# A change to a kernel

A Trainium2 kernel in raw Bass. Each change is traced through the code before it is run; then its result is given, and at the end why.

## The inputs

From the reference program:

~~~python
D_MODEL = 2048
BATCH = 1
SEQ = 256
DEPTH = 1
CHUNK = 64
MEM_LEN = 256
MIX = D_MODEL
EPS = 1e-6
NEG = -1e30
MLA_HEADS = 6
MLA_NOPE = 128
MLA_ROPE = 64
MLA_V = 128
MLA_Q_RANK = 512
MLA_KV_RANK = 256
ROPE_THETA = 10000.0
Q_BLOCK = 128
SSM_INNER = 768
SSM_HEAD_DIM = 64
SSM_HEADS = SSM_INNER // SSM_HEAD_DIM
SSM_GROUPS = 2
SSM_STATE = 128
SSM_CONV = 4
SSM_CONV_DIM = SSM_INNER + 2 * SSM_GROUPS * SSM_STATE
SWA_HEADS = 8
SWA_KV_HEADS = 2
SWA_HEAD_DIM = 64
SWA_WINDOW = 128
SWA_WINDOW_CHUNKS = SWA_WINDOW // CHUNK
X_HEADS = 4
X_HEAD_DIM = 128
D_FF = 5632
FFN_CONV = 3
MLA_COLS = MLA_Q_RANK + MLA_KV_RANK + MLA_ROPE
SSM_COLS = SSM_INNER + SSM_CONV_DIM + SSM_HEADS
SWA_COLS = (SWA_HEADS + 2 * SWA_KV_HEADS) * SWA_HEAD_DIM
IN_COLS = MLA_COLS + SSM_COLS + SWA_COLS
OUT_COLS = MLA_HEADS * MLA_V + SSM_INNER + SWA_HEADS * SWA_HEAD_DIM
kernel_name = "hybrid_mla_ssd_swa_stream_encoder"
~~~

The reference program's inputs, by name, type and shape:

~~~text
x: float32 [1, 256, 2048]
mem: float32 [1, 256, 2048]
positions: int32 [1, 256]
norm_mix: float32 [1, 2048]
w_in: float32 [1, 2048, 3660]
mla_q_norm: float32 [1, 512]
mla_w_uq: float32 [1, 512, 1152]
mla_kv_norm: float32 [1, 256]
mla_w_ukv: float32 [1, 256, 1536]
mla_out_norm: float32 [1, 768]
ssm_conv_w: float32 [1, 4, 1280]
ssm_conv_b: float32 [1, 1280]
ssm_dt_bias: float32 [1, 12]
ssm_a_log: float32 [1, 12]
ssm_d: float32 [1, 12]
ssm_norm: float32 [1, 768]
swa_sinks: float32 [1, 8]
swa_out_norm: float32 [1, 512]
w_out: float32 [1, 2048, 2048]
norm_cross: float32 [1, 2048]
norm_mem: float32 [1, 2048]
cross_wq: float32 [1, 2048, 512]
cross_wkv: float32 [1, 2048, 1024]
cross_wo: float32 [1, 512, 2048]
norm_ffn: float32 [1, 2048]
ffn_w_up: float32 [1, 2048, 11264]
ffn_conv_w: float32 [1, 3, 11264]
ffn_conv_b: float32 [1, 11264]
ffn_w_down: float32 [1, 5632, 2048]
norm_final: float32 [2048]
~~~

## The kernel

This version passes the check below. Parts that the changes do not touch are left out, as marked.

~~~python
from contextlib import ExitStack
import numpy as np
import concourse.bass as bass
from concourse import mybir
F32, F32R, I32 = mybir.dt.float32, mybir.dt.float32r, mybir.dt.int32
ALU, ACT, AX = mybir.AluOpType, mybir.ActivationFunctionType, mybir.AxisListType
P = 128
T = 256
TT = T // P
D = 2048
KD = D // P
M = 256
EPS = 1e-6
# ... lines 14 to 18 left out
MLA_H, NOPE, ROPE, VD = 6, 128, 64, 128
# ... lines 20 to 23 left out
N_XK, N_XV, N_CQ, N_KRDT, N_XBC, N_QKV, N_ZA, N_U, N_ZB, N_OUT, N_WQ, N_WO, N_FFN = 0, 4, 8, 14, 15, 25, 31, 34, 38, 41, 57, 61, 65
# ... lines 25 to 58 left out
def products(n):
    extra = {N_U: 3, N_U + 1: 3, N_U + 2: 6, N_U + 3: 1}
    return n + 1 + sum(v for m, v in extra.items() if m <= n)
def packed_vectors(v):
# ... lines 63 to 66 left out
    for name in ("norm_mix", "norm_cross", "norm_ffn", "mla_q_norm", "mla_kv_norm", "mla_out_norm", "ssm_norm", "swa_out_norm",
                 "ssm_conv_b", "ssm_conv_w", "ffn_conv_w", "ffn_conv_b"):
        part = rows(v[name])
# ... lines 70 to 79 left out
        self.sem, self.n = sem, 0
class Engine:
    def __init__(self, eng):
        self.eng, self.last = eng, None
    def mark(self, ins, signal):
        ins.then_inc(signal.sem, 1)
        signal.n = signal.n + 1
        self.last = signal
    def settle(self):
        self.eng.wait_ge(self.last.sem, self.last.n)
def encoder(nc, x, mem, positions, w_in, mla_w_uq, mla_w_ukv, w_out, cross_wq, cross_wkv, cross_wo, ffn_w_up, ffn_w_down,
            norm_final, table, vectors, mem_rows, x_rows, out):
    ctx = ExitStack()
    with ctx:
        def sb(name, shape, dt=F32):
            return ctx.enter_context(nc.sbuf_tensor(name, shape, dt))
        signals = {}
        def S(name):
            if name not in signals:
                signals[name] = Signal(ctx.enter_context(nc.semaphore(name)))
            return signals[name]
# ... lines 101 to 105 left out
        ch = sb("ch", [P, 6, T], F32R)
        cl = sb("cl", [P, 6, T], F32R)
        tab = sb("tab", [P, C_ALL])
        vecs = sb("vecs", [P, V_ALL])
        small = sb("small", [P, 112])
        arena = sb("arena", [P, 20400])
        bank = [ctx.enter_context(nc.psum_tensor(f"bank{i}", [P, 512], F32)) for i in range(8)]
# ... lines 113 to 138 left out
        zT = at(4096, 6, T)
# ... lines 140 to 149 left out
        vm = at(16640, TT, MLA_H * VD)
# ... lines 151 to 156 left out
        mem_tok = (at(13568, D), at(2048, D))
# ... lines 158 to 163 left out
        hres = at(2048 + 14000, TT, D)
        hwork = at(6144, TT, D)
        hjunk = at(2048, 4, 512)
# ... lines 167 to 169 left out
        gfin = at(13568, D)
        hf_diag, hf_scale = at(12800, TT, P), at(15616, T)
        up_low = at(13056, T)
        s_ss, s_var, s_std, s_r, s_t = 0, 2, 4, 6, 8
# ... lines 174 to 176 left out
        stat = sb("stat", [P, 2, 8])
        acum_dram = nc.dram_tensor("acum_rows", (SSM_H, T), F32).ap()
        acum_all = (at(5632, 6, T), at(11520, 5, T), at(10496, 1, T))
        def acum_of(h):
# ... lines 181 to 187 stand in the diff
        last_lo_ = ux[:, 4:8, :, :].rearrange("p a t b -> p (a t b)")
        warm = at(18432, P)
        block = ctx.enter_context(nc.Block())
        @block.sync
        def _(sp):
# ... lines 193 to 206 left out
            def load_mem(q, k0, k1):
                c0, c1 = (0 if k0 == 0 else 16 + k0 * T), 16 + k1 * T
                sp.dma_start(mem_part[:, c0:c1], mem_rows[:, c0:c1]).then_inc(S(f"mem_landed{q}").sem, 16)
# ... lines 210 to 259 left out
            for h0, part in zip((0, 6, 11), acum_all):
                count = part.shape[1]
                sp.dma_start(part, acum_dram[h0:h0 + count, :].partition_broadcast(P)).then_inc(S("acum_landed").sem, 16)
# ... lines 263 to 281 left out
            for m, (g, cb) in enumerate(OUT_CHUNKS):
                raw_free(N_OUT + m)
                load(N_OUT + m, rows(w_out)[:, 4 * g:4 * g + 4, cb * 512:(cb + 1) * 512], (4, 512))
                if m == 4:
                    sp.wait_ge(S("out_done").sem, A_X)
                    for t in range(TT):
                        sp.dma_start(hres[:, t, :], x[0, t * P:(t + 1) * P, :]).then_inc(S("residual_landed").sem, 16)
# ... lines 289 to 300 left out
            sp.dma_start(gfin[:, :], norm_final.partition_broadcast(P)).then_inc(S("gfin_landed").sem, 16)
# ... lines 302 to 312 left out
            sp.dma_start(out[0, 0:P, 0:1024], hwork[:, 0, 0:1024]).then_inc(S("out_stored").sem, 16)
            sp.wait_ge(S("out_ready0").sem, 2)
            sp.dma_start(out[0, 0:P, 1024:2048], hwork[:, 0, 1024:2048]).then_inc(S("out_stored").sem, 16)
            for piece in range(2):
                cols = slice(640 * piece, 640 * piece + 640)
                sp.wait_ge(S("out_ready1").sem, piece + 1)
                sp.dma_start(out[0, P:2 * P, cols], hwork[:, 1, cols]).then_inc(S("out_stored").sem, 16)
# ... lines 320 to 323 left out
        def _(pool):
            def ssd_seg(h):
                na0, na1, ea0 = (small[:, s_cols + 12 * k + h:s_cols + 12 * k + h + 1] for k in (2, 3, 4))
# ... lines 327 to 337 left out
            pool.wait_ge(S("gained").sem, 4)
            pool.tensor_scalar(hwork[:, 0, 1024:2048], hwork[:, 0, 1024:2048], small[:, s_r:s_r + 1], None, ALU.mult).then_inc(
                S("out_ready0").sem, 2)
        @block.scalar
        def _(act):
            a = Engine(act)
            def split(n, i=None, per=GROUP):
                act.wait_ge(S(f"raw_landed{n % RING}").sem, landed_at(n, i, per))
                if i is not None or n >= RING:
                    before = products(n - RING)
                    act.wait_ge(S("products_done").sem, before if i is None else i * per + before)
                a.mark(act.copy(hi[:, n % RING, :], raw[:, n % RING, :]), S("hi_ready"))
            def last_split(n, i):
# ... lines 351 to 361 stand in the diff
                for c0, c1 in zip(edges, edges[1:]):
                    c = slice(c0, c1)
                    a.mark(act.activation(hwork[:, t, c], hwork[:, t, c], ACT.Copy, scale=small[:, s_r + t:s_r + t + 1]), S("out_ready_act"))
            def last_root(t):
                act.wait_ge(S("final_var").sem, t + 1)
                a.mark(act.activation(small[:, s_std + t:s_std + t + 1], small[:, s_var + t:s_var + t + 1], ACT.Sqrt), S("final_std"))
            def token_root(name):
                act.wait_ge(S(f"{name}_var").sem, 1)
                a.mark(act.activation(small[:, s_std:s_std + 2], small[:, s_var:s_var + 2], ACT.Sqrt), S(f"{name}_std"))
            def block_squares(name, added, cb, first):
                for t in range(TT):
                    act.wait_ge(S(added).sem, first + t)
                    if cb >= 2:
                        a.settle()
                    a.mark(act.activation(hjunk[:, (TT * cb + t) % 4, :], hres[:, t, cb * 512:(cb + 1) * 512], ACT.Square,
                                          accum_out=parts[:, t, cb:cb + 1]), S(f"{name}_parts"))
            def mixed_root(name, c0, c1):
                act.wait_ge(S(f"{name}_var").sem, 1)
                a.mark(act.activation(mixed[:, 1, c0:c1], mixed[:, 0, c0:c1], ACT.Sqrt), S(f"{name}_std"))
            def mixer_hi(name, src, n, dst_h, g_col):
                a.settle()
# ... lines 383 to 393 left out
            def x_squares(q):
                act.wait_ge(S(f"x_landed{q // 2}").sem, 16)
                a.mark(act.activation(x_sq[:, q * 1024:(q + 1) * 1024], xT[:, 4 * q:4 * q + 4, :].rearrange("p a b -> p (a b)"),
                                      ACT.Square), S("x_sq"))
            def mem_squares(t):
                act.wait_ge(S("mem_landed0a").sem, 16 + 32)
                a.mark(act.activation(mem_tok[t], mem_tok[t], ACT.Square, accum_out=small[:, s_mem + t:s_mem + t + 1]), S("mem_act"))
            def squares(name, src, sq, n):
                a.settle()
                a.mark(act.activation(sq[:, 0:n * T], src.rearrange("p a b -> p (a b)"), ACT.Square), S(f"{name}_sq"))
# ... lines 404 to 411 left out
            def attend_exp(j):
# ... lines 413 to 417 left out
                for t in range(TT):
                    c0, c1 = span(j, t)
# ... lines 420 to 439 left out
            def wait_product(n):
                act.wait_ge(S("products_done").sem, products(n))
# ... lines 442 to 476 left out
            act.wait_ge(S("products_done").sem, products(3))
# ... lines 478 to 482 left out
            for g in range(4):
                split(N_XV + g + 3) if g < 3 else None
                act.wait_ge(S("x_scaled").sem, g + 1)
                act.wait_ge(S("products_done").sem, products(N_XV + g))
# ... lines 487 to 502 left out
            act.wait_ge(S("tile_summed").sem, summed(N_CQ + 5))
            squares("cq", cq_raw[:, 0:4, :], sq_cq, 4)
            squares("ckv", cq_raw[:, 4:6, :], sq_ckv, 2)
            def conv_first(n):
# ... lines 507 to 512 left out
                a.mark(act.copy(convraw[:, n % RING, :], bank[n % 3][:, 0:T]), S("tile_taken"))
            def conv_silu(n):
                c = n - N_XBC
                act.wait_ge(S("conv_done").sem, c + 1)
                a.mark(act.activation(xbcT[:, c, :], convacc[:, n % RING, :], ACT.Silu), S("xbc_ready"))
            def take_x_tok(b):
                act.wait_ge(S("xbc_turned").sem, b + 1)
                for k in range(2):
                    a.mark(act.copy(x_tok[:, :, (2 * b + k) * P:(2 * b + k + 1) * P],
                                    bank[3 + b][:, k * T:(k + 1) * T].rearrange("p (t c) -> p t c", c=P)), S("x_tok_ready"))
            for n in range(N_XBC, N_XBC + 10):
# ... lines 524 to 534 left out
                if n == 24:
                    feature_hi("cq", cq_raw, 4, ch, V_CQ)
# ... lines 537 to 541 left out
            for n in range(N_QKV, N_QKV + 6):
# ... lines 543 to 545 left out
                if n == N_QKV + 1:
                    feature_hi("ckv", cq_raw[:, 4:6, :], 2, ch[:, 4:6, :], V_CKV)
# ... lines 548 to 551 left out
                if k == 4:
                    take_low(n, n % 3, key_tile)
                    act.wait_ge(S("pads_ready").sem, 1)
                    act.wait_ge(S("tile_summed").sem, summed(n))
                    for g in range(2):
                        for half in range(2):
                            a.mark(act.copy(swa_key[g][half][64 * half:64 * half + 64, :], key_tile[64 * g:64 * g + 64, :]), S("kr_parts"))
                else:
                    take_low(n, n % 3, swa_q[:, k, :] if k < 4 else swa_v)
            def pair_step(n):
                old, new = pair_of(n - 1), pair_of(n)
# ... lines 563 to 568 stand in the diff
                if new is not None:
                    attend_exp(2 * new)
                    if n == N_U + 2:
                        take_u(n, range(1, 2))
# ... lines 573 to 575 left out
            def take_u(n, ms=None):
                first = products(n - 1)
                dsts = {0: [qn[:, h, :] for h in range(4)], 1: [qn[:, 4, :], qn[:, 5, :], qr[:, 0, :], qr[:, 1, :]],
                        2: [qr[:, 2, :]] + [kn[:, h, :] for h in range(6)]}[n - N_U]
                act.wait_ge(S("y_taken").sem, 6)
                for m, dst in enumerate(dsts):
                    if ms is not None and m not in ms:
                        continue
                    act.wait_ge(S("products_done").sem, first + m + 1)
                    a.mark(act.copy(dst, bank[(first + m) % 3][:, 0:T]), S("tile_taken"))
            for n in range(N_ZA, N_OUT + 1):
# ... lines 587 to 595 left out
                if n == 39:
                    mixer_hi("swa", o_swa, 4, ch, V_SWA)
                if n < N_U:
                    take_low(n, z_bank(n), zT[:, n - N_ZA, :])
                elif n < N_U + 2:
                    take_u(n)
                elif n == N_U + 2:
# ... lines 603 to 611 stand in the diff
            for n in range(N_OUT + 1, N_OUT + 16):
                cb, step_ = (n - N_OUT - 4) // 3, (n - N_OUT - 4) % 3
                if n == N_OUT + 4:
                    act.wait_ge(S("products_done").sem, products(n - 1))
                    mixer_hi("ssm", yT, 6, ch, V_SSM)
                if n == N_OUT + 1:
# ... lines 618 to 620 left out
                if n == N_OUT + 1:
                    mixed_root("heads", 0, 4)
                if n == N_OUT + 2:
                    mixed_root("ssm", 4, 6)
                if n in (N_OUT + 5, N_OUT + 6):
                    mem_squares(n - N_OUT - 5)
                if n == N_OUT + 8:
                    act.wait_ge(S("mem_vec").sem, 1)
                    a.mark(act.activation(small[:, s_mem + 4:s_mem + 6], small[:, s_mem + 2:s_mem + 4], ACT.Sqrt), S("mem_act"))
# ... lines 630 to 671 left out
            def ffn_group(i, last=False):
                def at_turn(v, per):
                    return i * per + v
                def gated_hi(k):
                    act.wait_ge(S("prod_ready").sem, at_turn(k + 1 + 4, 4))
                    a.mark(act.copy(ch[:, k, :], prod[:, :]), S("gated_hi"))
                def first_tap(c):
# ... lines 679 to 685 left out
                    if v == 1:
                        act.wait_ge(S("fconv_done").sem, at_turn(2 * k + 1, 8))
                        a.mark(act.activation(sil[:, :], cacc[:, s - 1, :], ACT.Silu), S("silu_ready"))
                    elif k > 0:
                        gated_hi(k - 1)
                def low_half(c):
                    act.wait_ge(S("products_done").sem, at_turn(products(N_FFN + c), GROUP))
                    a.mark(act.copy(up_low, bank[c % 2][:, T:2 * T]), S("up_low_taken"))
# ... lines 694 to 703 left out
                    if 0 < c < 8:
                        first_tap(c - 1)
            with act.Fori(0, GROUPS - 1) as i:
                ffn_group(i)
# ... lines 708 to 719 stand in the diff
        def _(dve):
            d = Engine(dve)
            step = S("vector_step")
            def go(ins, signal=None):
                d.mark(ins, signal or step)
                d.settle()
            def split(n, i=None, per=GROUP):
                v = n + 1
                dve.wait_ge(S("hi_ready").sem, v if i is None else i * per + v)
                if i is not None or n >= RING:
                    before = products(n - RING)
                    dve.wait_ge(S("products_done").sem, before if i is None else i * per + before)
                d.mark(dve.tensor_tensor(lo[:, n % RING, :], raw[:, n % RING, :], hi[:, n % RING, :].bitcast(F32), ALU.subtract),
                       S("lo_ready"))
            def last_lo(n, i):
                dve.wait_ge(S("hi_ready").sem, i * GROUP + n + 1)
                dve.wait_ge(S("products_done").sem, i * GROUP + products(N_FFN + 7))
                d.mark(dve.tensor_tensor(last_lo_, raw[:, n % RING, :], last_hi.bitcast(F32), ALU.subtract), S("lo_ready"))
# ... lines 738 to 742 left out
            def token_var(name, sums=None):
                src = small[:, s_ss:s_ss + 2] if sums is None else sums
                go(dve.tensor_scalar(small[:, s_var:s_var + 2], src, 1.0 / D, EPS, ALU.mult, ALU.add), S(f"{name}_var"))
# ... lines 746 to 748 left out
            def token_inverse(name, last=None):
                v, sd = small[:, s_var:s_var + 2], small[:, s_std:s_std + 2]
                r, t_ = small[:, s_r:s_r + 2], small[:, s_t:s_t + 2]
                dve.wait_ge(S(f"{name}_std").sem, 1)
                go(dve.reciprocal(r, sd))
# ... lines 754 to 760 stand in the diff
            def token_lo(name, g, g_col, b):
                dve.wait_ge(S(f"{name}_hi").sem, 2 * g + 2)
                for k in (2 * g, 2 * g + 1):
                    d.mark(dve.scalar_tensor_tensor(out=ul[:, k, :], in0=bank[b][:, (k % 2) * T:(k % 2 + 1) * T],
# ... lines 765 to 787 left out
            def feature_var(name, b, tmp, dim):
                dve.wait_ge(S(f"{name}_ss").sem, 1)
                go(dve.tensor_scalar(tmp[:, 0, :], bank[b][:, 0:T], 1.0 / dim, EPS, ALU.mult, ALU.add), S(f"{name}_var"))
# ... lines 791 to 800 left out
            def attend_mask(j):
# ... lines 802 to 810 left out
                else:
                    for t in range(TT):
                        ins = dve.scalar_tensor_tensor(out=s[:, t * T:(t + 1) * T], in0=b[:, t * T:(t + 1) * T],
                                                       scalar=small[:, s_t + t:s_t + t + 1], in1=mem_scale[:, :],
                                                       op0=ALU.mult, op1=ALU.mult)
                        d.mark(ins, S("scores_taken") if t == 1 else step)
                    d.settle()
                for t in range(TT):
                    c0, c1 = span(j, t)
# ... lines 820 to 824 left out
            def attend_norm(j):
# ... lines 826 to 830 left out
                for t in range(TT):
                    c0, c1 = span(j, t)
# ... lines 833 to 839 left out
            def sum_halves(n):
# ... lines 841 to 847 left out
                dve.wait_ge(S("low_taken").sem, summed(n))
                d.mark(dve.tensor_tensor(dst, bank[b][:, 0:T], dst, ALU.add), S("tile_summed"))
# ... lines 850 to 893 left out
            for n in range(N_CQ, N_CQ + 6):
# ... lines 895 to 907 left out
                if n == N_CQ + 2:
                    rest = 2 * np.pi
                    for _ in range(4):
                        e = 2.0 ** (np.floor(np.log2(rest)) - 10)
                        part = float(np.floor(rest / e) * e)
# ... lines 913 to 943 left out
            for n in range(N_XBC, N_XBC + 10):
# ... lines 945 to 983 left out
                if n == 23:
                    dve.wait_ge(S("dt_turned").sem, 1)
                    go(dve.tensor_copy(small[:, s_cols:s_cols + 60], bank[6][:, 0:60]), S("dt_cols_ready"))
# ... lines 987 to 989 left out
                if n == 24:
                    feature_scale("ckv", cq_raw[:, 4:6, :], 2, rtmp_b)
                    for g in range(2):
                        for half in range(2):
                            ins = dve.memset(swa_key[g][half][64 - 64 * half:128 - 64 * half, :], 0.0)
                            d.mark(ins, S("pads_ready") if g and half else step)
            split(N_QKV + 2)
            feature_lo("cq", cq_raw, 4, ch, cl, V_CQ)
# ... lines 998 to 1002 left out
            def ssd_weigh(h):
                dt0, dt1 = (small[:, s_cols + 12 * k + h:s_cols + 12 * k + h + 1] for k in (0, 1))
# ... lines 1005 to 1008 left out
                d.mark(dve.scalar_tensor_tensor(out=e[:, T:T + P], in0=e[:, T:T + P], scalar=dt1, in1=cbm[:, g, T:T + P],
                                                op0=ALU.mult, op1=ALU.mult), S("ssd_weights"))
            def take_y(pair):
# ... lines 1012 to 1027 stand in the diff
                        attend_mask(j)
                if n <= N_U or n == N_ZB + 2:
                    sum_halves(n - 1)
                split(n + 2)
# ... lines 1032 to 1036 left out
                if n == N_SSD + 1:
                    feature_lo("ckv", cq_raw[:, 4:6, :], 2, ch[:, 4:6, :], cl[:, 4:6, :], V_CKV)
                if pair is not None:
                    for j in (2 * pair, 2 * pair + 1):
                        attend_norm(j)
                if n == N_ZB + 1:
                    sum_halves(n - 1)
                if N_U + 2 <= n <= N_ZB:
# ... lines 1045 to 1052 stand in the diff
                    feature_lo("swa", o_swa, 4, ch, cl, V_SWA)
                    sum_tiles("swa", sq_swa, 4, sum_swa)
            def mixed_var(name, groups, b):
                dve.wait_ge(S(f"{name}_ss").sem, len(groups))
                for c, dim in groups:
                    ins = dve.tensor_scalar(mixed[:, 0, c:c + 2], bank[b][:, c:c + 2], 1.0 / dim, EPS, ALU.mult, ALU.add)
                    d.mark(ins, step if (c, dim) != groups[-1] else S(f"{name}_var"))
                d.settle()
            def mixed_rsqrt(name, groups):
                dve.wait_ge(S(f"{name}_std").sem, 1)
                v, sd, r_, t_ = (mixed[:, k, groups[0][0]:groups[-1][0] + 2] for k in range(4))
                go(dve.reciprocal(r_, sd))
                newton(r_, v, t_)
            def add_mixed(n, pair, cb, c):
                dve.wait_ge(S("products_done").sem, products(n))
                for t in range(TT):
                    block_ = hres[:, t, cb * 512:(cb + 1) * 512]
# ... lines 1070 to 1072 left out
            dve.wait_ge(S("gate_ready").sem, 1)
            go(dve.tensor_tensor(yT[:, :, :], yT[:, :, :], zT[:, :, :], ALU.mult), S("y_gated"))
# ... lines 1075 to 1077 left out
            for n in range(N_OUT + 1, N_OUT + 16):
                cb, step_ = (n - N_OUT - 4) // 3, (n - N_OUT - 4) % 3
                if n == N_OUT + 4:
                    feature_lo("ssm", yT, 6, ch, cl, V_SSM)
                split(n + 2)
                if n == N_OUT + 1:
                    mixed_rsqrt("heads", ((0, 512), (2, 768)))
                    dve.wait_ge(S("residual_landed").sem, 32)
                    add_mixed(N_OUT, 1, 0, 0)
                    mixed_var("ssm", ((4, 768),), 1)
                if n == N_OUT + 2:
                    mixed_rsqrt("ssm", ((4, 768),))
                    add_mixed(N_OUT + 1, 2, 1, 0)
                if n == N_OUT + 3:
                    add_mixed(N_OUT + 2, 3, 2, 0)
                if n == N_OUT + 4:
                    d.settle()
                    add_mixed(N_OUT + 3, 0, 3, 0)
                if n == N_OUT + 7:
                    dve.wait_ge(S("mem_act").sem, 2)
                    go(dve.tensor_scalar(small[:, s_mem + 2:s_mem + 4], small[:, s_mem:s_mem + 2], 1.0 / D, EPS, ALU.mult, ALU.add),
                       S("mem_vec"))
                if n == N_OUT + 9:
                    v, sd, r, t_ = (small[:, s_mem + k:s_mem + k + 2] for k in (2, 4, 6, 8))
                    dve.wait_ge(S("mem_act").sem, 3)
                    go(dve.reciprocal(r, sd))
                    newton(r, v, t_)
                    for t in range(TT):
                        d.mark(dve.tensor_scalar(mem_diag[:, t, :], ident, r[:, t:t + 1], None, ALU.mult), S("mem_vec"))
                if cb >= 0 and step_ == 2:
                    if cb == 0:
                        d.settle()
# ... lines 1110 to 1116 left out
            def add_bank(b, t, cb, signal):
                d.mark(dve.tensor_tensor(hres[:, t, cb * 512:(cb + 1) * 512], hres[:, t, cb * 512:(cb + 1) * 512], bank[b][:, :],
                                         ALU.add), signal)
# ... lines 1120 to 1148 left out
            for n in range(N_WO, N_WO + 4):
# ... lines 1150 to 1157 left out
                dve.wait_ge(S("products_done").sem, products(n))
# ... lines 1159 to 1169 left out
            def ffn_group(i, first=False, last=False):
                def at_turn(v, per):
                    return i * per + v
                def filter_rest(c):
                    s, v, k = c % 4, c % 2, c // 2
                    dve.wait_ge(S("fconv_first").sem, at_turn(c + 1, 8))
                    d.settle()
# ... lines 1177 to 1184 left out
                for c in range(GROUP):
# ... lines 1186 to 1203 left out
                    if c >= 9 and not last:
                        for cb in ((c - 9,) if c < 11 else (2, 3)):
                            dve.wait_ge(S("products_done").sem, at_turn(products(N_FFN + 8 + cb), GROUP))
                            for t in range(TT):
                                add_bank(FFN_BANKS[cb] + t, t, cb, S("ffn_added"))
            def gated_lo(k, at_turn):
                dve.wait_ge(S("gated_hi").sem, at_turn(k + 1, 4))
                d.mark(dve.tensor_tensor(cl[:, k, :], prod[:, :], ch[:, k, :].bitcast(F32), ALU.subtract), S("gated_lo"))
# ... lines 1212 to 1222 left out
            for s in per:
                s.n = start[s] + per[s] * (GROUPS - 1)
            dve.wait_ge(S("gfin_landed").sem, 16)
            ffn_group(GROUPS - 1, last=True)
# ... lines 1227 to 1234 stand in the diff
                go(dve.tensor_scalar(t_, t_, -0.5, 1.5, ALU.mult, ALU.add))
                go(dve.tensor_tensor(r, r, t_, ALU.mult), S("final_r"))
            def last_scale(t, edges):
# ... lines 1238 to 1252 stand in the diff
        def _(pe):
            done = S("products_done").sem
            def ready(n, i=None, per=0):
                pe.wait_ge(S("lo_ready").sem, n + 1 if i is None else i * per + n + 1)
            def three(dst, wh, wl, xh, xl, start, stop, stationary_x=False):
                if stationary_x:
                    pe.matmul(dst, xh, wh, start=start, stop=False)
                    pe.matmul(dst, xh, wl, start=False, stop=False)
                    return pe.matmul(dst, xl, wh, start=False, stop=stop)
                pe.matmul(dst, wh, xh, start=start, stop=False)
                pe.matmul(dst, wh, xl, start=False, stop=False)
                return pe.matmul(dst, wl, xh, start=False, stop=stop)
            def tile_product(n, b, cols=P, mid=None, lo_signal=None, ks=(0, KD)):
                s = n % RING
                for k in range(*ks):
# ... lines 1268 to 1271 left out
                    last = three(bank[b][0:cols, 0:T], hi[:, s, k * P:k * P + cols], lo[:, s, k * P:k * P + cols],
# ... lines 1273 to 1291 left out
            def row_product(n, xh, xl, k0, b0, start, stop, signal=True, ks=range(4), mid=None):
                s = n % RING
                for t in range(TT):
                    if t == 1 and mid:
                        mid()
                    for k in ks:
                        last = three(bank[b0 + t][:, :], hi[:, s, k * 512:(k + 1) * 512], lo[:, s, k * 512:(k + 1) * 512],
                                     xh[:, k0 + k, t * P:(t + 1) * P], xl[:, k0 + k, t * P:(t + 1) * P],
                                     start and k == ks[0], stop and k == ks[-1], stationary_x=True)
# ... lines 1301 to 1342 left out
            def scores(j):
# ... lines 1344 to 1354 left out
                for t in range(TT):
                    c0, c1 = span(j, t)
# ... lines 1357 to 1440 left out
            for n in range(N_CQ, N_CQ + 6):
                if n >= N_CQ + 3:
                    pe.wait_ge(S("tile_summed").sem, summed(n - 3))
# ... lines 1444 to 1446 left out
            pe.wait_ge(S("tile_summed").sem, summed(N_KRDT - 3))
            tile_product(N_KRDT, N_KRDT % 3, ROPE + SSM_H)
            def w_in_tile(n, mid=None):
                if N_KRDT <= n - 3 < N_QKV:
                    pe.wait_ge(S("tile_taken").sem, TAKEN_XBC + n - 3 - N_KRDT)
                else:
                    pe.wait_ge(S("tile_summed").sem, summed(n - 3))
# ... lines 1454 to 1465 left out
            for n in range(N_XBC, N_QKV + 2):
# ... lines 1467 to 1469 left out
                if n == 23:
                    pe.wait_ge(S("dt_rows_ready").sem, 1)
                    pe.wait_ge(S("ckv_var").sem, 1)
                    for k, (row, t) in enumerate(((0, 0), (0, 1), (2, 0), (2, 1), (3, 0))):
# ... lines 1474 to 1501 left out
            def latent_tile(index, w0, wcols, k0, kn_, s):
                if index < 3:
                    pe.wait_ge(S("tile_summed").sem, summed(N_ZA + index))
                else:
                    pe.wait_ge(S("tile_taken").sem, TAKEN_U + index - 2)
                b = bank[(products(N_U - 1) + index) % 3]
                for k in range(kn_):
                    o = w0 + k * wcols
                    last = three(b[:, 0:T], hi[:, s, o:o + P], lo[:, s, o:o + P], ch[:, k0 + k, :], cl[:, k0 + k, :], k == 0, k == kn_ - 1)
                last.then_inc(done, 1)
            def latent_values(t, s):
                for b, c0, c1 in ((3 + 2 * t, 0, 512), (4 + 2 * t, 512, 768)):
                    for k in range(2):
                        o = k * MLA_H * VD
                        last = three(bank[b][:, 0:c1 - c0], hi[:, s, o + c0:o + c1], lo[:, s, o + c0:o + c1],
                                     ch[:, 4 + k, t * P:(t + 1) * P], cl[:, 4 + k, t * P:(t + 1) * P], k == 0, k == 1,
                                     stationary_x=True)
                last.then_inc(done, 1)
            for n in range(N_SSD, N_OUT):
                s = n % RING
                turn, new = pair_of(n - 1), pair_of(n)
                if n == N_PAIR:
                    pe.wait_ge(S("tile_summed").sem, summed(N_QKV + 5))
                    pe.wait_ge(S("kr_parts").sem, 2 + 4)
                    for t in range(TT):
                        last = pe.transpose(bank[7][:, t * P:(t + 1) * P], swa_v[:, t * P:(t + 1) * P], ident)
                    last.then_inc(S("v_turned").sem, 1)
                    pe.wait_ge(S("seg_ready").sem, SSM_H)
                if n == N_PAIR + 1:
# ... lines 1531 to 1537 stand in the diff
                    pe.wait_ge(S("rotated").sem, 2 + n - N_ZB)
                if new is not None:
                    both(scores, new)
                def mid():
# ... lines 1542 to 1545 left out
                if N_U <= n < N_ZB:
                    ready(n)
                if n < N_U:
                    w_in_tile(n, mid)
                elif n == N_U:
# ... lines 1551 to 1555 left out
                elif n == N_U + 1:
# ... lines 1557 to 1561 left out
                elif n == N_U + 2:
# ... lines 1563 to 1567 left out
                elif n == N_U + 3:
# ... lines 1569 to 1572 left out
                else:
                    pe.wait_ge(S("tile_taken").sem, TAKEN_U + 15 + (n - N_ZB) - 2)
# ... lines 1575 to 1578 left out
            def head_sums():
                pe.wait_ge(S("tile_summed").sem, summed(N_ZB + 2))
# ... lines 1581 to 1591 left out
            for cb in range(4):
                n = N_OUT + cb
# ... lines 1594 to 1642 left out
            row_product(N_WO, ch, cl, 0, 0, True, False, signal=False, ks=range(2))
            ready(N_WO + 1)
            pe.wait_ge(S("scores_taken").sem, A_X + 4)
            row_product(N_WO + 1, ch, cl, 0, 2, True, False, signal=False, ks=range(2))
# ... lines 1647 to 1649 left out
            for k in (0, 1):
                wh = hi[:, third % RING, k * 512:(k + 1) * 512]
                pe.matmul(bank[4][:, :], ch[:, k, 0:P], wh, start=(k == 0), stop=False)
                pe.matmul(bank[4][:, :], cl[:, k, 0:P], wh, start=False, stop=False)
            both(head_out, A_X // 2 + 1)
            ready(third)
            for k in (0, 1):
                pe.matmul(bank[4][:, :], ch[:, k, 0:P], lo[:, third % RING, k * 512:(k + 1) * 512], start=False, stop=False)
            for k in (0, 1):
                three(bank[5][:, :], hi[:, third % RING, k * 512:(k + 1) * 512], lo[:, third % RING, k * 512:(k + 1) * 512],
                      ch[:, k, P:T], cl[:, k, P:T], k == 0, False, stationary_x=True)
            pe.wait_ge(S("cross_lo").sem, 2)
            for cb in (0, 1):
                row_product(N_WO + cb, ch, cl, 0, 2 * cb, False, True, ks=range(2, 4))
            def turn_hf(cb):
                turn_block("hf", "cross_added", cb, TT * cb + TT, lambda g: g)
            for cb in (2, 3):
                ready(N_WO + cb)
                row_product(N_WO + cb, ch, cl, 0, 2 * cb, cb == 3, True, ks=range(2 if cb == 2 else 0, 4), mid=lambda: turn_hf(cb - 2))
            turn_hf(2)
            def last_blocks(i, t, cb, ks, signal):
                n = N_FFN + 8 + cb
                s = n % RING
                if t == 0:
                    ready(n, i, GROUP)
                for k in ks:
                    cols = slice(k * 512, (k + 1) * 512)
                    wh, wl = (last_hi[:, cols], last_lo_[:, cols]) if cb == 3 else (hi[:, s, cols], lo[:, s, cols])
                    last_ = three(bank[LAST_BANKS[t][cb]][:, :], wh, wl, ch[:, k, t * P:(t + 1) * P], cl[:, k, t * P:(t + 1) * P],
# ... lines 1679 to 1684 stand in the diff
                    if first and c == 0:
                        pe.wait_ge(S("hf_lo").sem, 8)
                        wide_product(N_FFN, 0, ks=(0, 8))
                        turn_hf(3)
# ... lines 1689 to 1699 left out
                if last:
                    pe.wait_ge(S("gated_lo").sem, i * 4 + 3)
                    for cb in (0, 1):
                        for t in range(TT):
                            last_blocks(i, t, cb, range(3), False)
                    pe.wait_ge(S("gated_lo").sem, i * 4 + 4)
# ... lines 1706 to 1713 stand in the diff
                    ready(N_FFN + c, i, GROUP)
                    row_product(N_FFN + c, ch, cl, 0, FFN_BANKS[c - 8], True, False, signal=False, ks=range(3))
                pe.wait_ge(S("gated_lo").sem, i * 4 + 4)
                for c in (8, 9):
                    row_product(N_FFN + c, ch, cl, 0, FFN_BANKS[c - 8], False, True, ks=range(3, 4))
                for c in (10, 11):
                    ready(N_FFN + c, i, GROUP)
                    if c == 11:
                        pe.wait_ge(S("ffn_added").sem, i * 8 + 2)
                    row_product(N_FFN + c, ch, cl, 0, FFN_BANKS[c - 8], True, True)
            ffn_group(0, True)
            with pe.Fori(1, GROUPS - 1) as i:
# ... lines 1726 to 1731 stand in the diff
TAKEN_XBC = 1
TAKEN_U = TAKEN_XBC + 10
N_SSD = 27
N_PAIR = 33
def summed(n):
    return n - N_CQ + 1 - (11 if n > N_KRDT else 0) - (4 if n >= N_ZB else 0)
def z_bank(n):
    return n % 3 if n < N_U else (n - N_ZB + 1) % 3
def hx_bank(g):
    return (4, 5, 0, 1)[g % 4]
def pair_of(n):
    if N_PAIR <= n < N_PAIR + A_MLA // 2:
        return n - N_PAIR
    if N_ZB <= n < N_OUT:
        return n - N_ZB + A_MLA // 2
# ... lines 1747 to 1756 left out
def kernel(**inputs):
# ... lines 1758 to 1774 left out
    args.append(nc.dram_tensor("out_0_dram", (1, T, D), F32, kind="ExternalOutput").ap())
# ... lines 1776 to 1778 left out
~~~

## The check

Each version is built for the chip and then run in the instruction-level simulator with its race detector on. The run must end, and the outputs must be finite and agree with the reference within bounds. A version can fail by a data race, a semaphore race, a deadlock, NaN or inf, wrong values, a read of memory that it has not written, or a refusal by the build. The simulator fills memory that was never written with NaN and refuses most reads of bytes that still belong to an earlier tile.

## Change 1, to the kernel above

~~~diff
--- before.py
+++ after.py
@@ -181,7 +181,7 @@
             return acum_all[h // 6][:, h % 6, :] if h < 11 else acum_all[2][:, 0, :]
         mem_scale = sb("mem_scale", [P, T])
         mixed = sb("mixed", [P, 4, 6])
-        parts = sb("parts", [P, TT, 4])
+        parts = sb("parts", [P, TT, 5])
         row12 = sb("row12", [SSM_H, 4])
         assert arena.shape[1] >= 18176 + 768 + 256
         last_hi = ux[:, 0:4, :, :].rearrange("p a t b -> p (a t b)")
@@ -351,11 +351,12 @@
                 act.wait_ge(S(f"raw_landed{n % RING}").sem, landed_at(n, i, GROUP))
                 act.wait_ge(S("products_done").sem, i * GROUP + products(N_FFN + 7))
                 a.mark(act.copy(last_hi, raw[:, n % RING, :]), S("hi_ready"))
-            def last_squares(t, cb):
-                act.wait_ge(S("last_added").sem, 4 * t + cb + 1)
+            def last_squares(t, piece):
+                c0, c1 = LAST_PIECES[t][piece]
+                act.wait_ge(S("last_added").sem, 4 * t + piece + 1)
                 a.settle()
-                a.mark(act.activation(hjunk[:, (4 * t + cb) % 4, :], hres[:, t, cb * 512:(cb + 1) * 512], ACT.Square,
-                                      accum_out=parts[:, t, cb:cb + 1]), S(f"final_parts{t}"))
+                a.mark(act.activation(hjunk[:, (4 * t + piece) % 4, 0:c1 - c0], hres[:, t, c0:c1], ACT.Square,
+                                      accum_out=parts[:, t, piece:piece + 1]), S(f"final_parts{t}"))
             def act_scale(t, gained, edges):
                 act.wait_ge(S("final_r").sem, t + 1)
                 act.wait_ge(S("gained").sem, gained)
@@ -563,6 +564,9 @@
                 if old is not None:
                     attend_turned(2 * old)
                     attend_turned(2 * old + 1)
+                if n == N_OUT:
+                    act.wait_ge(S("tile_summed").sem, summed(n - 1))
+                    a.mark(act.activation(zT[:, :, :], zT[:, :, :], ACT.Silu), S("gate_ready"))
                 split(n + 2)
                 if n == N_U + 2:
                     take_u(n, range(0, 1))
@@ -603,9 +607,10 @@
                     take_u(n, range(2, 7))
                 elif N_ZB <= n < N_OUT:
                     take_low(n, z_bank(n), zT[:, 3 + n - N_ZB, :])
-                if n == 40:
-                    act.wait_ge(S("tile_summed").sem, summed(n))
-                    a.mark(act.activation(zT[:, :, :], zT[:, :, :], ACT.Silu), S("gate_ready"))
+                if n == N_U + 3:
+                    for part, b, w in ((slice(0, 512), 5, 512), (slice(512, 768), 6, 256)):
+                        act.wait_ge(S("products_done").sem, products(N_U + 2) + 2)
+                        a.mark(act.copy(vm[:, 1, part], bank[b][:, 0:w]), S("vm1_ready"))
             squares("mla", o_mla, sq_mla, 6)
             act.wait_ge(S("products_done").sem, products(N_OUT - 1))
             mixer_hi("mla", o_mla, 6, uh[:, 10:16, :], V_MLA)
@@ -708,12 +713,12 @@
             ffn_group(GROUPS - 1, True)
             act.activation(small[:, 110:111], ones[:, 0:1], ACT.Sqrt)
             for t in range(TT):
-                for cb in range(4):
-                    if (t, cb) == (1, 2):
+                for piece in range(len(LAST_PIECES[t])):
+                    if (t, piece) == (1, 2):
                         act_scale(0, 2, (0, 512, 1024))
-                    last_squares(t, cb)
+                    last_squares(t, piece)
                 last_root(t)
-            act_scale(1, 8, (1280, 2048))
+            act_scale(1, 9, (1280, 2048))
             act.wait_ge(S("out_ready_act").sem, 3)
             act.dma_start(out[0, P:2 * P, 1280:2048], hwork[:, 1, 1280:2048]).then_inc(S("out_stored").sem, 16)
         @block.vector
@@ -754,7 +759,7 @@
                 newton(r, v, t_, last)
             def sum_parts(name):
                 dve.wait_ge(S(f"{name}_parts").sem, 8)
-                go(dve.tensor_reduce(small[:, s_ss:s_ss + 2], parts[:, :, :], AX.X, ALU.add))
+                go(dve.tensor_reduce(small[:, s_ss:s_ss + 2], parts[:, :, 0:4], AX.X, ALU.add))
             def diagonal(name, diag):
                 for t in range(TT):
                     d.mark(dve.tensor_scalar(diag[:, t, :], ident, small[:, s_r + t:s_r + t + 1], None, ALU.mult), S(f"{name}_diagonal"))
@@ -1012,16 +1017,16 @@
                 dve.wait_ge(S("ssd_used").sem, 2 * pair + 2)
                 d.mark(dve.scalar_tensor_tensor(out=yT[:, pair, :], in0=xbcT[:, pair, :], scalar=vecs[:, V_D + pair:V_D + pair + 1],
                                                 in1=bank[5 + pair % 2][:, 0:T], op0=ALU.mult, op1=ALU.add), S("y_taken"))
-            def take_vm(t):
-                dve.wait_ge(S("products_done").sem, products(N_U + 2) + t + 1)
-                d.mark(dve.tensor_copy(vm[:, t, 0:512], bank[3 + 2 * t][:, :]), S("vm_ready"))
-                d.mark(dve.tensor_copy(vm[:, t, 512:768], bank[4 + 2 * t][:, 0:256]), S("vm_ready"))
+            def take_vm():
+                dve.wait_ge(S("products_done").sem, products(N_U + 2) + 1)
+                d.mark(dve.tensor_copy(vm[:, 0, 0:512], bank[3][:, :]), S("vm0_ready"))
+                d.mark(dve.tensor_copy(vm[:, 0, 512:768], bank[4][:, 0:256]), S("vm0_ready"))
             for n in range(N_SSD, N_OUT + 1):
                 if n == N_PAIR:
                     dve.wait_ge(S("v_turned").sem, 1)
                     d.mark(dve.tensor_copy(v_tok[:, :, :], bank[7][:, 0:T].rearrange("p (t c) -> p t c", c=P)), S("v_tok_ready"))
                 if n == N_U + 3:
-                    take_vm(0)
+                    take_vm()
                 pair = pair_of(n)
                 if pair is not None:
                     for j in (2 * pair, 2 * pair + 1):
@@ -1045,8 +1050,6 @@
                     k = n - N_U - 2
                     dve.wait_ge(S("tile_taken").sem, TAKEN_U + 7 + k)
                     rotate(qr[:, k, :])
-                if n == N_U + 3:
-                    take_vm(1)
                 if n == N_ZB + 2:
                     sum_halves(n)
                 if n == 39:
@@ -1227,8 +1230,13 @@
             def last_rsqrt(t):
                 ss, v, sd, r, t_ = (small[:, s + t:s + t + 1] for s in (s_ss, s_var, s_std, s_r, s_t))
                 dve.wait_ge(S(f"final_parts{t}").sem, 4)
-                go(dve.tensor_reduce(ss, parts[:, t, :], AX.X, ALU.add))
-                go(dve.tensor_scalar(v, ss, 1.0 / D, EPS, ALU.mult, ALU.add), S("final_var"))
+                go(dve.tensor_reduce(ss, parts[:, t, 0:4], AX.X, ALU.add))
+                if t == 0:
+                    go(dve.tensor_scalar(v, ss, 1.0 / D, EPS, ALU.mult, ALU.add), S("final_var"))
+                else:
+                    go(dve.tensor_scalar(t_, ss, 1.0 / D, EPS, ALU.mult, ALU.add))
+                    dve.wait_ge(S(f"final_parts{t}").sem, 5)
+                    go(dve.scalar_tensor_tensor(out=v, in0=parts[:, t, 4:5], scalar=1.0 / D, in1=t_, op0=ALU.mult, op1=ALU.add), S("final_var"))
                 dve.wait_ge(S("final_std").sem, t + 1)
                 go(dve.reciprocal(r, sd))
                 go(dve.scalar_tensor_tensor(out=t_, in0=r, scalar=r, in1=v, op0=ALU.mult, op1=ALU.mult))
@@ -1238,15 +1246,21 @@
                 for c0, c1 in zip(edges, edges[1:]):
                     c = slice(c0, c1)
                     d.mark(dve.tensor_scalar(hwork[:, t, c], hwork[:, t, c], small[:, s_r + t:s_r + t + 1], None, ALU.mult), S(f"out_ready{t}"))
+            def gain_piece(t, piece):
+                c = slice(*LAST_PIECES[t][piece])
+                d.settle()
+                d.mark(dve.tensor_tensor(hwork[:, t, c], hres[:, t, c], gfin[:, c], ALU.mult), S("gained"))
             for t in range(TT):
-                for cb in range(4):
-                    dve.wait_ge(S("last_done").sem, 4 * t + cb + 1)
-                    cols = slice(cb * 512, (cb + 1) * 512)
-                    add_bank(LAST_BANKS[t][cb], t, cb, S("last_added"))
-                    d.settle()
-                    d.mark(dve.tensor_tensor(hwork[:, t, cols], hres[:, t, cols], gfin[:, cols], ALU.mult), S("gained"))
-                    if (t, cb) == (1, 0):
+                for piece, (c0, c1) in enumerate(LAST_PIECES[t]):
+                    dve.wait_ge(S("last_done").sem, 4 * t + piece + 1)
+                    b = bank[LAST_BANKS[t][piece] if piece < 3 or t == 0 else LAST_HALF_BANKS[piece - 3]]
+                    d.mark(dve.tensor_tensor(hres[:, t, c0:c1], hres[:, t, c0:c1], b[:, 0:c1 - c0], ALU.add), S("last_added"))
+                    if t == 0 or piece < 2:
+                        gain_piece(t, piece)
+                    if (t, piece) == (1, 0):
                         last_rsqrt(0)
+            for piece in (2, 3, 4):
+                gain_piece(1, piece)
             last_rsqrt(1)
             last_scale(1, (0, 640, 1280))
         @block.tensor
@@ -1531,7 +1545,9 @@
                     pe.wait_ge(S("y_taken").sem, 6)
                     pe.wait_ge(S("v_tok_ready").sem, 1)
                 if n >= N_ZB:
-                    pe.wait_ge(S("vm_ready").sem, 2 if n == N_ZB else 4)
+                    pe.wait_ge(S("vm0_ready").sem, 2)
+                if n > N_ZB:
+                    pe.wait_ge(S("vm1_ready").sem, 2)
                 if turn is not None:
                     both(turn_probs, turn)
                 if n >= N_ZB:
@@ -1679,6 +1695,13 @@
                                   k == 0, k == 3, stationary_x=True)
                 if signal:
                     last_.then_inc(S("last_done").sem, 1)
+            def last_half(i, half):
+                b = bank[LAST_HALF_BANKS[half]][:, 0:256]
+                pe.wait_ge(S("last_added").sem, 1)
+                for k in range(4):
+                    cols = slice(k * 512 + half * 256, k * 512 + half * 256 + 256)
+                    last_ = three(b, last_hi[:, cols], last_lo_[:, cols], ch[:, k, P:T], cl[:, k, P:T], k == 0, k == 3, stationary_x=True)
+                last_.then_inc(S("last_done").sem, 1)
             def ffn_group(i, first=False, last=False):
                 for c in range(8):
                     n = N_FFN + c
@@ -1706,8 +1729,12 @@
                     for t in range(TT):
                         for cb in (0, 1):
                             last_blocks(i, t, cb, range(3, 4), True)
-                        for cb in (2, 3):
-                            last_blocks(i, t, cb, range(4), True)
+                        last_blocks(i, t, 2, range(4), True)
+                        if t == 0:
+                            last_blocks(i, t, 3, range(4), True)
+                        else:
+                            last_half(i, 0)
+                            last_half(i, 1)
                     return
                 for c in (8, 9):
                     pe.wait_ge(S("gated_lo").sem, i * 4 + 3)
@@ -1726,6 +1753,8 @@
                 ffn_group(i)
             ffn_group(GROUPS - 1, last=True)
 FFN_BANKS = (2, 4, 6, 2)
+LAST_PIECES = (((0, 512), (512, 1024), (1024, 1536), (1536, 2048)), ((0, 512), (512, 1024), (1024, 1536), (1536, 1792), (1792, 2048)))
+LAST_HALF_BANKS = (1, 2)
 LAST_BANKS = ((2, 3, 4, 5), (6, 7, 0, 1))
 WQ_BANKS = (2, 7, 0, 1)
 OUT_CHUNKS = [(3, cb) for cb in range(4)] + [(g, cb) for cb in range(4) for g in range(3)]
~~~

### Trace

1. Hunks in order.
- `parts` grows from [P,2,4] to [P,2,5].
- ACT `last_squares` takes a piece: `hjunk`, `hres`, `parts[:, t, piece]`, `final_parts{t}`.
- `pair_step(N_OUT)` gains the Silu over `zT` (`gate_ready`); the copy at n == 40 goes.
- ACT at n == N_U+3 copies banks 5 and 6 into `vm[:, 1]` and marks `vm1_ready`.
- The ACT tail loops over `LAST_PIECES[t]`; `act_scale(1, 9, ...)`.
- `sum_parts` reads columns 0:4.
- DVE `take_vm()` handles t=0 only (`vm0_ready`); `take_vm(1)` goes.
- `last_rsqrt(1)` adds column 4 after the other four.
- The DVE tail uses `gain_piece`, deferred for (1, 2..4).
- PE waits `vm0_ready` and `vm1_ready`.
- `last_half` writes banks 1 and 2; the PE tail uses it at t=1; constants are added.

2. Does the moved Silu still see complete data? N_OUT=41, so the wait is `summed(40)` = 40-8+1-11-4 = 18. ACT issues `take_low(40, ...)` at n=40. DVE at n=40 runs `sum_halves(39)` and then, under `if n == N_ZB + 2`, `sum_halves(40)`. That sum needs `low_taken` from ACT's n=40 trip, which precedes `pair_step(41)`. No cycle arises: DVE reaches it without anything from ACT at 41. The `split(43)` on DVE at n=41 waits for `hi_ready`, which ACT marks after the Silu, and the Silu needs only n=40 work. The call of `pair_step` is in left-out lines; `split(n + 2)` lives in it, and DVE's loop to `N_OUT + 1` also needs split 43, which agrees with a call at 41. DVE's `dve.wait_ge(S("gate_ready").sem, 1)` guards the product `yT * zT`. That closes the gate.

3. Is the ACT wait for the second value tile correct? `products(36)` = 37+3+3+6 = 49; the wait is 51. `products(37)` = 51, so n=37 has two products, and `latent_values` increments `done` once per t. For t=1 its banks are 3+2=5 (512 columns) and 4+2=6 (256 columns). The copies use 5 with 512 and 6 with 256, into 0:512 and 512:768. They match.

4. Can ACT stall for ever there? At n=37 ACT has already done `pair_step(37)` with split 39. PE's n=37 needs `ready(37)`, whose low half DVE makes at n=35, and earlier products. DVE at n=37 waits for 50, then splits 39, whose `hi_ready` is marked. `rotate(qr[:, 1, :])` waits `tile_taken` at TAKEN_U+8, marked by ACT's n=36 copies. Nothing waits on a later ACT step.

5. Are banks 5, 6 and `vm[:, 1]` safe against others? Old PE order waited `vm_ready` 2 at n=38, covering only t=0, and 4 from 39. New: `vm0_ready` 2 at n≥38, `vm1_ready` 2 at n>38. The same points are protected. At n=38, `turn = pair_of(37)` is None, so no probabilities are turned; the bank numbers in `scores` are left out, but the former DVE reads of 5 and 6 were equally unguarded at n=38, and DVE's later mask at 38 could not have ordered PE's earlier score write. ACT now reads where DVE read, with the same exposure to PE. New pairs are ACT on 5/6 against DVE on 3/4: different banks, which the Trainium skill's PSUM page allows.

6. Moving the writer could lose the order that DVE's own waits gave against old users of bytes 17408..18175. Did anything on DVE use them late? Their earlier owners are in left-out lines. Product 51 follows PE's `ready(37)`, so all DVE work before split 37 at n=35 is ordered. Later DVE work includes `attend_norm` at n=35, whose result PE turns at n=36, and `rotate` at n=36, whose kind repeats at n=38 after `vm` is live and so cannot use these bytes. `y_taken` ≥ 6 is awaited by ACT in `take_u`. After use, `hres` (16048 on) overlaps `vm`, but its DMA waits `out_done` at A_X, after PE passed `vm1_ready`. This closes on the visible lines.

7. Tail on PE. For t=0: cb 0,1,2,3 give `last_done` 1..4, banks 2,3,4,5. For t=1: cb 0,1,2 give 5,6,7 on banks 6,7,0; halves give 8 and 9 on banks 1 and 2. Bank 2 held (0,0). Is it free? `pe.wait_ge(S("last_added").sem, 1)` requires DVE's first add, which reads bank 2 and is the first increment of `last_added`; no other reader of that bank follows, since `gain_piece` reads `hres`. Bank 1 was already the target of (1,3) in the passing version, at the same place. The weights `last_hi` and `last_lo_` were made ready by `last_blocks(i, 0, 3, ...)` at t=0.

8. Index check of `last_half`: half 0, k=3 gives columns 1536:1792 of [P,2048]; half 1 gives 1792:2048. Output columns are 1536+256·half, matching pieces 3 and 4. Stationary `ch[:, k, P:T]` is 128 by 128, moving 256 columns, destination 256 columns. `start` occurs at k=0 only, within one bank per half, so no open group loses its bits; bank 2's old group was finished.

9. DVE tail. Waits are 4t+piece+1: 1..4, then 5..9, equal to PE's nine. Banks: pieces 0..2 at t=1 use 6,7,0; piece 3 uses `LAST_HALF_BANKS[0]`=1; piece 4 uses 2. `last_added` reaches 9. Adds (1,2), (1,3), (1,4) have no settle between them but touch disjoint columns. `gain_piece(1, 2)` begins with `d.settle()` on `last_added` 9, so all three adds have completed.

10. ACT tail. `last_squares(1, 4)` waits 9. `hjunk` index is 8%4=0, shared with (1,0) and (0,0); `a.settle()` before each Square orders the overwrite. `accum_out` goes to `parts[:, 1, 4:5]`, now in shape. `act_scale(0, 2, ...)` needs `gained` 2 and `final_r` 1: DVE calls `last_rsqrt(0)` after (1,0), needing four squares and `last_root(0)`, all earlier on ACT. No cycle.

11. Is the split statistic right and ordered? `final_parts1` ≥ 4 means columns 0..3 done, as ACT is FIFO; DVE reduces 0:4 while ACT may write column 4, which is disjoint. Then `t_` = ss/D+EPS, settled by `go`; wait 5; v = parts4/D + t_, with `final_var` incremented to 2. `last_root(1)` waits 2 and sits after all squares. The later Newton step overwrites `t_` only after v is settled. Operands are [P,1] SBUF, legal on VectorE. For t=0 the arithmetic is unchanged.

12. Output stage. `gained` order: 1..4, 5, 6, then 7, 8, 9. Pool's 4 still means all of t=0. `act_scale(1, 9, (1280, 2048))` reads pieces 2, 3, 4, complete at 9. DVE's `last_scale(1, (0, 640, 1280))` touches disjoint columns, after its own settled steps. `out_ready1` still gets two increments and `out_ready_act` three.

13. `sum_parts` with 0:4 of a five-wide row skips the never-written column, so no NaN enters. Growth is 8 bytes per partition and one semaphore net; neither total can be formed from the printed lines.

14. Weighing: the counters traced (51, 9, 9, 9, 5) match their increments, and no fault was found. The riskiest access is the reuse of bank 2 by the second half, closed by `pe.wait_ge(S("last_added").sem, 1)`. Remaining doubt lies in the left-out arena owners and score banks. The forecast is a pass.

Verdict before the run: it passes the check (chance of passing: 88 in 100).

### Result

The version passed the check.

## Why change 1 passed

A near version failed with a data race:

~~~text
PsumBankConflict: PSUM bank conflict (core 0): DVE READ(bank1) and the earlier PE WRITE(bank1) both use PSUM bank 1, partitions 0-31, and nothing orders them: the earlier instruction is PE instruction #6420 and engine DVE is only synchronized with PE instructions through #6408.
Prior Instruction I-7545 :  PE Matmult out=[dt.float32@bank1_set+256:[[512, 128], [1, 256]]] in=[dt.float32r@ux_set+1792:[[8192, 128], [1, 256]], dt.float32r@cl_set+896:[[1536, 128], [1, 128]]] start_tensor_calc=False stop_tensor_calc=True tile_size=(128, 128) tile_position=(0, 0)  update:S[last_done]++1
[cut]
~~~

From that version to this one:

~~~diff
--- before.py
+++ after.py
@@ -1254,6 +1254,6 @@
                 for piece, (c0, c1) in enumerate(LAST_PIECES[t]):
                     dve.wait_ge(S("last_done").sem, 4 * t + piece + 1)
-                    b = bank[LAST_BANKS[t][c0 // 512]]
-                    d.mark(dve.tensor_tensor(hres[:, t, c0:c1], hres[:, t, c0:c1], b[:, c0 % 512:c0 % 512 + c1 - c0], ALU.add), S("last_added"))
+                    b = bank[LAST_BANKS[t][piece] if piece < 3 or t == 0 else LAST_HALF_BANKS[piece - 3]]
+                    d.mark(dve.tensor_tensor(hres[:, t, c0:c1], hres[:, t, c0:c1], b[:, 0:c1 - c0], ALU.add), S("last_added"))
                     if t == 0 or piece < 2:
                         gain_piece(t, piece)
@@ -1697,5 +1697,6 @@
                     last_.then_inc(S("last_done").sem, 1)
             def last_half(i, half):
-                b = bank[LAST_BANKS[1][3]][:, half * 256:half * 256 + 256]
+                b = bank[LAST_HALF_BANKS[half]][:, 0:256]
+                pe.wait_ge(S("last_added").sem, 1)
                 for k in range(4):
                     cols = slice(k * 512 + half * 256, k * 512 + half * 256 + 256)
@@ -1754,4 +1755,5 @@
 FFN_BANKS = (2, 4, 6, 2)
 LAST_PIECES = (((0, 512), (512, 1024), (1024, 1536), (1536, 2048)), ((0, 512), (512, 1024), (1024, 1536), (1536, 1792), (1792, 2048)))
+LAST_HALF_BANKS = (1, 2)
 LAST_BANKS = ((2, 3, 4, 5), (6, 7, 0, 1))
 WQ_BANKS = (2, 7, 0, 1)
~~~

The delicate place is the last column block of the second token tile. PE now computes it as two products, and DVE may add the first half once `last_done` reaches 8, while PE still runs the twelve matmuls of the second.

The near version put both halves in bank 1, at `half * 256`. Its message names PE #6420, the matmul at `bank1_set+256` that updates `last_done`, and a DVE read of bank 1 synchronized only through #6408. That is twelve instructions earlier, so the end of the first half. Disjoint columns do not help: the skill's PSUM page and the message both go by bank and 32-partition quadrant.

Here `LAST_HALF_BANKS = (1, 2)` separates the halves, and DVE selects the same banks with `LAST_HALF_BANKS[piece - 3]`. Bank 2 earlier held piece (0, 0). Its only reader in the tail before the second half is written there is the first add, and `pe.wait_ge(S("last_added").sem, 1)` makes PE wait for that add's completion. Each half's add waits for its own count, 8 or 9. Removing that wait alone was not run, nor was a chip.

The trace in hindsight. The forecast was right. Step 7 decided it, with step 9 matching DVE's banks; neither said that DVE reads one half while PE writes the other, which is why one bank fails.

Step 4 is false in "marked by ACT's n=36 copies": `TAKEN_U + 8` is the fourth copy at n=35, after four at n=34 and three at n=35. Step 6 is wrong in its unit: 17408..18175 are fp32 columns of `arena`, not bytes.

Step 5 rested on the unprinted `A_MLA` and score banks, step 6 on unprinted arena owners, step 2 partly on the left-out call of `pair_step`. The pass shows no conflict there in the simulator.

To carry over. When one PSUM result is split so that its first part is consumed earlier, check that the next part is written to another bank or 32-partition quadrant, not just other columns, or only after a wait for the first part's reader, and that a wait covers the last reader of the bank it reuses.
